# Shorter engine waits around attention: mask by minimum, deferred attention tail inside the following branch phase, earlier gate setup, PSUM bank and engine rebalancing

A Trainium2 kernel in raw Bass for eight cores, reviewed for correctness before it was run.

## The reference

~~~python
import jax, jax.numpy as jnp
from jax import lax
import numpy as np
D_MODEL = 2048
BATCH = 8
SEQ = 2048
DEPTH = 1
GM_WIDTH = 2048
CHUNK = 128
GM_GROUPS = 16
GM_GROUP_DIM = GM_WIDTH // GM_GROUPS
MLA_HEADS = 16
Q_LORA = 512
KV_LORA = 256
QK_NOPE = 128
QK_ROPE = 64
V_HEAD = 128
ROPE_THETA = 10000.0
Q_BLOCK = 128
D_FF = 5632
CONV_W = 3
EPS = 1e-6
N_MOD = 6
IN_SIZES = (GM_WIDTH, GM_WIDTH, Q_LORA, KV_LORA, QK_ROPE, D_MODEL, D_MODEL)
IN_COLS = sum(IN_SIZES)
IN_SPLITS = tuple(int(s) for s in np.cumsum(IN_SIZES)[:-1])
kernel_name = "hybrid_gmlp_mla_convffn_block"
def rmsnorm(x, g):
    xf = x.astype(jnp.float32)
    y = xf * lax.rsqrt(jnp.mean(xf * xf, axis=-1, keepdims=True) + EPS)
    return (y * g.astype(jnp.float32)).astype(x.dtype)
def layernorm(x, g, b):
    xf = x.astype(jnp.float32)
    mu = jnp.mean(xf, axis=-1, keepdims=True)
    var = jnp.mean(jnp.square(xf - mu), axis=-1, keepdims=True)
    y = (xf - mu) * lax.rsqrt(var + EPS)
    return (y * g.astype(jnp.float32) + b.astype(jnp.float32)).astype(x.dtype)
def rope_tables(positions, dtype):
    inv = ROPE_THETA ** (-jnp.arange(0, QK_ROPE, 2, dtype=jnp.float32) / QK_ROPE)
    ang = positions.astype(jnp.float32)[..., None] * inv
    return jnp.cos(ang).astype(dtype), jnp.sin(ang).astype(dtype)
def apply_rope(x, cos, sin):
    x1, x2 = jnp.split(x, 2, axis=-1)
    return jnp.concatenate([x1 * cos - x2 * sin, x2 * cos + x1 * sin], axis=-1)
def gmlp_spatial_gating(u, v, ln_g, ln_b, w_s, b_s):
    B, S, _ = v.shape
    v = layernorm(v, ln_g, ln_b)
    v = v.reshape(B, S // CHUNK, CHUNK, GM_GROUPS, GM_GROUP_DIM)
    mask = jnp.tril(jnp.ones((CHUNK, CHUNK), dtype=w_s.dtype))
    mixed = jnp.einsum('bnpgd,gqp->bnqgd', v, w_s * mask) + b_s.T[None, None, :, :, None]
    return u * mixed.reshape(B, S, GM_WIDTH)
def mla_attention(q_lat, kv_lat, k_pe, positions, q_norm_g, w_uq, kv_norm_g, w_ukv):
    B, S, _ = q_lat.shape
    q = (rmsnorm(q_lat, q_norm_g) @ w_uq).reshape(B, S, MLA_HEADS, QK_NOPE + QK_ROPE)
    kv = (rmsnorm(kv_lat, kv_norm_g) @ w_ukv).reshape(B, S, MLA_HEADS, QK_NOPE + V_HEAD)
    q_nope, q_pe = q[..., :QK_NOPE], q[..., QK_NOPE:]
    k_nope, v = kv[..., :QK_NOPE], kv[..., QK_NOPE:]
    cos, sin = rope_tables(positions, q.dtype)
    q_pe = apply_rope(q_pe, cos[:, :, None], sin[:, :, None])
    k_pe = apply_rope(k_pe, cos, sin)
    q = jnp.concatenate([q_nope, q_pe], axis=-1)
    k = jnp.concatenate([k_nope, jnp.broadcast_to(k_pe[:, :, None], (B, S, MLA_HEADS, QK_ROPE))], axis=-1)
    scale = (QK_NOPE + QK_ROPE) ** -0.5
    n_blocks = S // Q_BLOCK
    q_blocks = q.reshape(B, n_blocks, Q_BLOCK, MLA_HEADS, QK_NOPE + QK_ROPE).transpose(1, 0, 2, 3, 4)
    key_pos = jnp.arange(S)
    def attend(args):
        qb, i = args
        s = jnp.einsum('bqhd,bkhd->bhqk', qb, k).astype(jnp.float32) * scale
        q_pos = i * Q_BLOCK + jnp.arange(Q_BLOCK)
        causal = key_pos[None, :] <= q_pos[:, None]
        s = jnp.where(causal[None, None], s, -1e30)
        p = jax.nn.softmax(s, axis=-1).astype(v.dtype)
        return jnp.einsum('bhqk,bkhd->bqhd', p, v)
    o = lax.map(attend, (q_blocks, jnp.arange(n_blocks)))
    return o.transpose(1, 0, 2, 3, 4).reshape(B, S, MLA_HEADS * V_HEAD)
def causal_dwconv(h, w, b):
    S = h.shape[1]
    hp = jnp.pad(h, ((0, 0), (CONV_W - 1, 0), (0, 0)))
    return sum(w[k] * hp[:, k:k + S] for k in range(CONV_W)) + b
def setup_inputs(seed: int = 0) -> dict:
    key = jax.random.key(seed)
    ks = jax.random.split(key, 32)
    f32 = jnp.float32
    nrm = lambda k, shape, s: jax.random.normal(k, shape, f32) * s
    gain = lambda k, n: 1.0 + 0.02 * jax.random.normal(k, (n,), f32)
    offset = jax.random.randint(ks[2], (BATCH, 1), 0, 4096, dtype=jnp.int32)
    positions = (jnp.arange(SEQ, dtype=jnp.int32)[None, :] + offset).astype(jnp.int32)
    return {
        "x": nrm(ks[0], (BATCH, SEQ, D_MODEL), 1.0),
        "c": nrm(ks[1], (BATCH, D_MODEL), 1.0),
        "positions": positions,
        "w_ada": nrm(ks[3], (D_MODEL, N_MOD * D_MODEL), 0.5 * D_MODEL ** -0.5),
        "b_ada": nrm(ks[4], (N_MOD * D_MODEL,), 0.01),
        "pre_norm1_g": gain(ks[5], D_MODEL),
        "w_in": nrm(ks[6], (D_MODEL, IN_COLS), D_MODEL ** -0.5),
        "gm_ln_g": gain(ks[7], GM_WIDTH),
        "gm_ln_b": nrm(ks[8], (GM_WIDTH,), 0.01),
        "gm_w_s": nrm(ks[9], (GM_GROUPS, CHUNK, CHUNK), CHUNK ** -0.5),
        "gm_b_s": 1.0 + 0.02 * jax.random.normal(ks[10], (GM_GROUPS, CHUNK), f32),
        "w_branch_a": nrm(ks[11], (GM_WIDTH, D_MODEL), GM_WIDTH ** -0.5),
        "q_norm_g": gain(ks[12], Q_LORA),
        "w_uq": nrm(ks[13], (Q_LORA, MLA_HEADS * (QK_NOPE + QK_ROPE)), Q_LORA ** -0.5),
        "kv_norm_g": gain(ks[14], KV_LORA),
        "w_ukv": nrm(ks[15], (KV_LORA, MLA_HEADS * (QK_NOPE + V_HEAD)), KV_LORA ** -0.5),
        "w_branch_b": nrm(ks[16], (MLA_HEADS * V_HEAD, D_MODEL), (MLA_HEADS * V_HEAD) ** -0.5),
        "w_out": nrm(ks[17], (D_MODEL, D_MODEL), D_MODEL ** -0.5),
        "post_norm1_g": gain(ks[18], D_MODEL),
        "pre_norm2_g": gain(ks[19], D_MODEL),
        "w_up": nrm(ks[20], (D_MODEL, 2 * D_FF), D_MODEL ** -0.5),
        "conv_w": nrm(ks[21], (CONV_W, 2 * D_FF), CONV_W ** -0.5),
        "conv_b": nrm(ks[22], (2 * D_FF,), 0.01),
        "w_down": nrm(ks[23], (D_FF, D_MODEL), D_FF ** -0.5),
        "post_norm2_g": gain(ks[24], D_MODEL),
    }
def reference(x, c, positions, w_ada, b_ada, pre_norm1_g, w_in, gm_ln_g, gm_ln_b, gm_w_s, gm_b_s,
              w_branch_a, q_norm_g, w_uq, kv_norm_g, w_ukv, w_branch_b, w_out, post_norm1_g,
              pre_norm2_g, w_up, conv_w, conv_b, w_down, post_norm2_g):
    B = x.shape[0]
    mod = (jax.nn.silu(c) @ w_ada + b_ada).reshape(B, N_MOD, D_MODEL)
    shift1, scale1, gate1 = mod[:, None, 0], mod[:, None, 1], mod[:, None, 2]
    shift2, scale2, gate2 = mod[:, None, 3], mod[:, None, 4], mod[:, None, 5]
    for _ in range(DEPTH):
        h = rmsnorm(x, pre_norm1_g) * (1.0 + scale1) + shift1
        z = h @ w_in
        u, v, q_lat, kv_lat, k_pe, g_a, g_b = jnp.split(z, IN_SPLITS, axis=-1)
        y_a = gmlp_spatial_gating(jax.nn.gelu(u), jax.nn.gelu(v), gm_ln_g, gm_ln_b, gm_w_s, gm_b_s) @ w_branch_a
        y_b = mla_attention(q_lat, kv_lat, k_pe, positions, q_norm_g, w_uq, kv_norm_g, w_ukv) @ w_branch_b
        merged = jax.nn.sigmoid(g_a) * y_a + jax.nn.sigmoid(g_b) * y_b
        x = x + gate1 * rmsnorm(merged @ w_out, post_norm1_g)
        h = rmsnorm(x, pre_norm2_g) * (1.0 + scale2) + shift2
        up = causal_dwconv(h @ w_up, conv_w, conv_b)
        gate_h, val_h = jnp.split(up, 2, axis=-1)
        ffn = (jax.nn.silu(gate_h) * val_h) @ w_down
        x = x + gate2 * rmsnorm(ffn, post_norm2_g)
    return x
~~~

## The kernel before

This version passed the check below.

Parts that the change does not touch are left out, as marked.

~~~python
import numpy as np
import concourse.bass as bass
import concourse.mybir as mybir
from concourse.bass_utils import run_bass_kernel_spmd
F32 = mybir.dt.float32
BF16 = mybir.dt.bfloat16
I32 = mybir.dt.int32
AF = mybir.ActivationFunctionType
ALU = mybir.AluOpType
AX = mybir.AxisListType
SIZE = {F32: 4, I32: 4, BF16: 2}
D = 2048
S = 2048
KC = D // 128
NB = 2
NT = S // NB
NTT = NT // 128
EPS = 1e-6
D_FF = 5632
FC = D_FF // 128
DOWN_ROWS = [*range(33, 44), *range(0, 16), *range(27, 33), *range(16, 27)]
C_BADA, C_G1, C_G2, C_GP1, C_GP2, C_LNG, C_LNB, C_QG, C_KVG, C_C, C_CW, C_CB = (
    0, 96, 112, 128, 144, 160, 176, 192, 196, 198, 214, 478)
C_INV, C_SGN, C_NPI, C_NPS = 566, 567, 568, 569
NCOL = 570
# ... lines 26 to 30 left out
class Prog:
    ENG = ("pe", "act", "dve", "pool", "sp")
    def __init__(self, nc):
        self.nc = nc
        self.ops = {e: [] for e in self.ENG}
        self.sems = {e: nc.alloc_semaphore("s_" + e) for e in self.ENG}
# ... lines 37 to 43 left out
    def dsem(self, name):
        if name not in self.dsems:
            s = self.nc.alloc_semaphore("d_" + name)
# ... lines 47 to 139 left out
    def wait_stores(self, eng, names):
        waits = [(self.dsem(n), self.dcnt[self.dsem(n)]) for n in names]
        self.ops[eng].append((waits, None, None))
    def emit(self):
        nc, ops, semobj = self.nc, self.ops, self.semobj
# ... lines 145 to 169 left out
class WPool:
    def __init__(self, P, nc, nslots, elems):
        self.P = P
        self.slots = [nc.alloc_sbuf_tensor("wslot%d" % i, [128, elems], BF16) for i in range(nslots)]
# ... lines 174 to 176 left out
        self.live = 1
    def declare(self, tag, src, kc, ncols):
        self.plan.append((tag, src, kc, ncols))
    def _issue(self, i):
        tag, src, kc, ncols = self.plan[i]
        s = i % len(self.slots)
        dst = self.slots[s][:, 0:kc * ncols].rearrange("p (k o) -> p k o", k=kc)
        self.P.dma("pool", "w%d" % s, lambda e, dst=dst, src=src: e.dma_start(out=dst, in_=src), writes=[dst])
    def next(self, tag):
        i = self.cur
        assert self.plan[i][0] == tag, (self.plan[i][0], tag)
        while self.issued < min(len(self.plan), i + 1 + len(self.slots) - self.live):
            self._issue(self.issued)
            self.issued += 1
# ... lines 191 to 194 left out
O_U, O_V, O_QL, O_KVL, O_KPE, O_GA, O_GB = 0, 2048, 4096, 4608, 4864, 4928, 6976
SCALE = float(192 ** -0.5)
PI = float(np.pi)
def build():
    nc = bass.Bass("TRN2", target_bir_lowering=False)
    P = Prog(nc)
    dt = lambda name, shape, ty, kind: nc.dram_tensor(name, shape, ty, kind=kind).ap()
# ... lines 202 to 217 left out
    gg_d = nc.dram_tensor("gg_scr", [2, D], F32).ap()
    k_d = nc.dram_tensor("k_scr", [16, 128, NT], BF16).ap()
    v_d = nc.dram_tensor("v_scr", [16, 128, 8 * 129], BF16).ap()
    wm_d = nc.dram_tensor("wm_scr", [128, 2048], BF16).ap()
    cg_d = nc.dram_tensor("cg_scr", [128, 2048], F32).ap()
    h1_d = nc.dram_tensor("h1_scr", [NTT, 128, KC * 128], BF16).ap()
    sb = lambda name, shape, ty: nc.alloc_sbuf_tensor("sb_" + name, shape, ty)
    cols = sb("cols", [128, NCOL], F32)
    modc = sb("modc", [128, 96], F32)
    prm = sb("prm", [128, 4, KC], F32)
    scb = sb("scb", [128, KC], BF16)
    ident = sb("ident", [128, 128], BF16)
    ones = sb("ones", [128, 128], BF16)
    stat = sb("stat", [128, 256], F32)
    epsc = sb("epsc", [128, 1], F32)
    onef = sb("onef", [128, 1], F32)
    scf = sb("scf", [128, KC], F32)
    halo = sb("halo", [128, 2 * FC, 2], F32)
    big = sb("big", [128, 32768], BF16)
    mrg = sb("mrg", [128, KC, NT], BF16)
    scr = sb("scr", [128, 12304], BF16)
    xtr = sb("xtr", [128, 10272], BF16)
    kvgT = sb("kvgT", [128, 2, S], BF16)
    kpe_dup = sb("kpe_dup", [128, S], BF16)
    ps = [nc.alloc_psum_tensor("ps%d" % i, [128, 512], F32) for i in range(8)]
    wp = WPool(P, nc, 3, KC * 512)
    hT = big[:, 0:16384].rearrange("p (n k q) -> p n k q", n=NTT, k=KC)
# ... lines 245 to 252 left out
    tmpb = [scr[:, 10240:10752], scr[:, 11264:11776]]
    tmpf = [scr[:, 10240:11264].bitcast(F32), scr[:, 11264:12288].bitcast(F32)]
    sqb = [scr[:, 0:512], scr[:, 512:1024]]
    posi = scr[:, 2048:4096].bitcast(I32)
# ... lines 257 to 259 left out
    Qr = [[oT[:, 14, :], oT[:, 15, :]], [scr[:, 2048:3072], scr[:, 3072:4096]]]
    ptx = sb("ptx", [128, 1024], BF16)
    ptile = [scr[:, 8208 + 512 * k:8208 + 512 * (k + 1)] for k in range(4)] + [ptx[:, 0:512], ptx[:, 512:1024]]
    ons = [scr[:, a:a + 512].rearrange("p (s d) -> p s d", s=4) for a in (10256, 11792)]
    rt1 = scr[:, 10768:11792].bitcast(F32)
    qgT = xtr[:, 0:4096].rearrange("p (c t) -> p c t", c=4)
    cos2 = xtr[:, 4096:5120]
    sin_s = xtr[:, 5120:6144]
    KV = ((scr[:, 4096:6144], scr[:, 6144:8208].rearrange("p (k d) -> p k d", k=16)),
          (xtr[:, 6144:8192], xtr[:, 8192:10256].rearrange("p (k d) -> p k d", k=16)))
    gg1b = xtr[:, 0:4096].bitcast(F32)
    acca = [xtr[:, 8224:9248].bitcast(F32), xtr[:, 9248:10272].bitcast(F32)]
    y1 = big[:, :].bitcast(F32).rearrange("p (n o) -> p n o", n=8)
    upb = []
# ... lines 274 to 277 left out
    y2b = scr[:, 0:8192].bitcast(F32).rearrange("p (n o) -> p n o", n=8)
    y2c = xtr[:, 0:8192].bitcast(F32).rearrange("p (n o) -> p n o", n=8)
    x1p = ([xtr[:, 8192:10240].bitcast(F32), scr[:, 10240:12288].bitcast(F32), scr[:, 8192:10240].bitcast(F32),
            xtr[:, 0:2048].bitcast(F32), xtr[:, 2048:4096].bitcast(F32)],
           [kvgT[:, 0, :].bitcast(F32), kvgT[:, 1, :].bitcast(F32), kpe_dup[:, :].bitcast(F32)])
    y2q = ptx[:, :].bitcast(F32)
    xs1 = [scr[:, 0:4096].bitcast(F32), scr[:, 4096:8192].bitcast(F32)]
    xn1 = [scr[:, 8192:10240], xtr[:, 0:2048]]
    hs1 = [xtr[:, 2048:4096].rearrange("p (k q) -> p k q", k=KC), xtr[:, 4096:6144].rearrange("p (k q) -> p k q", k=KC)]
    gg2c = [scr[:, 8192:9216].bitcast(F32), scr[:, 9216:10240].bitcast(F32)]
    def gT(f):
# ... lines 289 to 292 left out
        return scr[:, 10240 + (f - 42) * NT:10240 + (f - 41) * NT]
    rot = {"n": 0, "lo": 4, "cnt": 4}
    def gbank():
        b = rot["lo"] + rot["n"] % rot["cnt"]
        rot["n"] += 1
        return ps[b][:, :]
    prot = {"n": 0}
    def pbank():
        b = 1 + prot["n"] % 7
        prot["n"] += 1
        return ps[b][:, :]
    def mm(out, pairs, reads):
        def go(e):
# ... lines 306 to 309 left out
    def act(out, in_, func, reads=(), writes=(), **kw):
        extra = [kw[k] for k in ("scale", "bias") if k in kw and not isinstance(kw[k], float)]
        acc = [kw["accum_out"]] if "accum_out" in kw else []
        P.op("act", lambda e: e.activation(out=out, in_=in_, func=func, **kw),
             reads=[in_] + extra + list(reads), writes=[out] + acc + list(writes))
    def tt(out, in0, in1, op, eng="dve"):
        P.op(eng, lambda e: e.tensor_tensor(out=out, in0=in0, in1=in1, op=op), reads=[in0, in1], writes=[out])
    def ts(out, in0, s1, s2, op0, op1=None, eng="dve"):
        extra = [s for s in (s1, s2) if s is not None and not isinstance(s, float)]
        kw = {} if op1 is None else {"op1": op1}
        P.op(eng, lambda e: e.tensor_scalar(out=out, in0=in0, scalar1=s1, scalar2=s2, op0=op0, **kw),
             reads=[in0] + extra, writes=[out])
    def stt(out, in0, s, in1, op0, op1):
        extra = [] if isinstance(s, float) else [s]
        P.op("dve", lambda e: e.scalar_tensor_tensor(out=out, in0=in0, scalar=s, in1=in1, op0=op0, op1=op1),
             reads=[in0, in1] + extra, writes=[out])
    def copy(out, in_, eng="dve"):
        P.op(eng, lambda e: e.tensor_copy(out=out, in_=in_), reads=[in_], writes=[out])
    def recip(out, in_):
# ... lines 329 to 331 left out
    def consts(plan):
        if plan:
            return
        P.op("pool", lambda e: e.memset(epsc[:, :], EPS), writes=[epsc[:, :]])
        P.op("pool", lambda e: e.memset(ones[:, :], 1.0), writes=[ones[:, :]])
        P.dma("sp", "cols", lambda e: e.dma_start(out=cols[:, :], in_=cols_d), writes=[cols[:, :]])
        f = xtr[:, 0:256].bitcast(F32)
        P.op("pool", lambda e: e.memset(f, 1.0), writes=[f])
        P.op("pool", lambda e: e.affine_select(out=f, in_=f, pattern=[[-1, 128]], compare_op=ALU.is_equal, fill=0.0,
                                               base=0, channel_multiplier=1), reads=[f], writes=[f])
        copy(ident[:, :], f, "pool")
        P.op("pool", lambda e: e.memset(halo[:, :, :], 0.0), writes=[halo[:, :, :]])
        P.op("pool", lambda e: e.memset(onef[:, :], 1.0), writes=[onef[:, :]])
        act(scb[:, :], cols[:, C_C:C_C + KC], AF.Silu)
        act(scf[:, :], cols[:, C_C:C_C + KC], AF.Silu)
    def ada(plan, j):
        if plan:
            wp.declare(("ada", j), wsrc(w_ada_d, j), KC, 512)
            return
        wv = wp.next(("ada", j))
        out = gbank()
# ... lines 353 to 358 left out
        P.op("pe", go, reads=[wv, scb[:, :]], writes=[out])
        tt(modc[:, 4 * j:4 * j + 4], out[:, 0:4], cols[:, C_BADA + 4 * j:C_BADA + 4 * j + 4], ALU.add)
    bgq = []
    def bg(n):
        while n > 0 and bgq:
            bgq.pop(0)()
            n -= 1
    def ada_bg(plan, j):
# ... lines 367 to 371 left out
        def piece(kc):
            s = scf[:, kc:kc + 1]
            if kc == 0:
                ts(acc, wv[:, 0, :], s, None, ALU.mult)
            else:
                stt(acc, wv[:, kc, :], s, acc, ALU.mult, ALU.add)
        def total():
# ... lines 379 to 381 left out
                    ins = e.matmul(out[:, oc:oc + 1], lhsT=acc[:, oc * 128:(oc + 1) * 128], rhs=onef[:, 0:1], start=True, stop=True)
                return ins
            P.op("pe", go, reads=[acc, onef[:, :]], writes=[out])
            tt(modc[:, 4 * j:4 * j + 4], out[:, 0:4], cols[:, C_BADA + 4 * j:C_BADA + 4 * j + 4], ALU.add)
        bgq.extend([lambda kc=kc: piece(kc) for kc in range(KC)])
        bgq.extend([lambda: None] * 4 + [total])
    def mod_in(sl):
        c = 16 + 48 * sl
        stt(prm[:, 2 * sl, :], modc[:, c:c + KC], 1.0, cols[:, C_G1 + 16 * sl:C_G1 + 16 * sl + KC], ALU.add, ALU.mult)
    def mod_gate(sl):
        c = 32 + 48 * sl
        out = prm[:, 2 * sl + 1, :]
        tt(out, modc[:, c:c + KC], cols[:, C_GP1 + 16 * sl:C_GP1 + 16 * sl + KC], ALU.mult)
        bank = gbank()
        f, rows = xtr[:, 7968:8224].bitcast(F32), xtr[0:16, 7712:7968].bitcast(F32)
        P.op("pool", lambda e: e.memset(f, 1.0), writes=[f])
        P.op("pool", lambda e: e.affine_select(out=f, in_=f, pattern=[[-1, 128]], compare_op=ALU.is_equal, fill=0.0,
                                               base=0, channel_multiplier=1), reads=[f], writes=[f])
        P.op("pe", lambda e: e.transpose(out=bank[0:16, 0:128], in_=out, identity=f), reads=[out, f], writes=[bank])
        copy(rows, bank[0:16, 0:128])
        P.dma("sp", "gg", lambda e: e.dma_start(out=gg_d[sl:sl + 1, :].rearrange("o (k p) -> (o k) p", p=128), in_=rows),
              reads=[rows], writes=[("gg", sl)])
    def gscale(sl, kc):
        return prm[:, 2 * sl, kc:kc + 1]
    def gshift(sl, kc):
        return modc[:, 48 * sl + kc:48 * sl + kc + 1]
    def rstd(out, sq, n):
        act(out, sq, AF.Sqrt, scale=1.0 / n, bias=epsc[:, 0:1])
        recip(out, out)
    def turn(src, b, sl, dst):
        for half in range(2):
            pv = ps[2 * b + half][:, :].bitcast(BF16)
            def tr(e, half=half, pv=pv):
                for k in range(8):
                    kc = half * 8 + k
                    ins = e.transpose(out=pv[:, k * 128:(k + 1) * 128], in_=src[:, kc * 128:(kc + 1) * 128], identity=ident[:, :])
                return ins
            P.op("pe", tr, reads=[src, ident[:, :]], writes=[pv])
            for k in range(8):
                kc = half * 8 + k
# ... lines 422 to 429 left out
    def rows_norm(b, xs, xn):
        sq, rs = stat[:, 2 * b:2 * b + 1], stat[:, 2 * b + 1:2 * b + 2]
        act(xn[b], xs[b], AF.Square, accum_out=sq)
        rstd(rs, sq, D)
        ts(xn[b], xs[b], rs, None, ALU.mult)
    def opening(plan):
        if not plan:
            load_x(0, 0, x_d)
            load_x(1, 128, x_d)
        for j in range(8):
# ... lines 440 to 446 left out
            for half in range(2):
                pv = ps[2 * b + half][:, :].bitcast(BF16)
                src = xn[b][:, half * 1024:(half + 1) * 1024]
                def tr(e, pv=pv, src=src):
                    for k in range(8):
                        ins = e.transpose(out=pv[:, k * 128:(k + 1) * 128], in_=src[:, k * 128:(k + 1) * 128], identity=ident[:, :])
# ... lines 453 to 481 left out
    def gmlp_load(plan, blk):
# ... lines 483 to 485 left out
        if blk == 1:
            P.dma("sp", "wml", lambda e: e.dma_start(out=scr[:, 0:2048], in_=wm_d), reads=[("wm",)], writes=[WmT])
            P.dma("sp", "cgl", lambda e: e.dma_start(out=cgf, in_=cg_d), reads=[("cg",)], writes=[Cg])
            return
        P.dma("pool", "wm", lambda e: e.dma_start(out=WmT, in_=wsT_d), writes=[WmT])
        P.op("pool", lambda e: e.affine_select(out=WmT, in_=WmT, pattern=[[0, 16], [1, 128]], compare_op=ALU.is_ge,
                                               fill=0.0, base=0, channel_multiplier=-1), reads=[WmT], writes=[WmT])
        P.dma("sp", "bs", lambda e: e.dma_start(out=bsb.rearrange("p g q -> p (g q)"), in_=bs_d.partition_broadcast(128)),
              writes=[bsb])
    def gmlp_setup(plan):
        if plan:
            return
        for q4 in range(4):
            out = ps[q4][:, :]
            def go(e, q4=q4, out=out):
                for k in range(4):
# ... lines 502 to 509 left out
        P.dma("sp", "cgs", lambda e: e.dma_start(out=cg_d, in_=cgf), reads=[Cg], writes=[("cg",)])
    def banks(lo, cnt):
        rot["lo"], rot["cnt"] = lo, cnt
    def vphase(plan, blk):
        banks(4, 4)
        for j in range(4):
            if plan:
                wp.declare(("v", blk, j), wsrc(w_uv_d, 4 + j), KC, 512)
            else:
                wp.live = 2 if blk == 0 else 1
                wv = wp.next(("v", blk, j))
                for n in range(8):
# ... lines 522 to 529 left out
                    out = gbank()
                    h = hT[:, n, :, :]
                    mm(out, [(h[:, kc, :], wv[:, kc, :]) for kc in range(KC)], [wv, h])
                    av = A3[:, n, j * 512:(j + 1) * 512]
                    c = 128 + 4 * n + j
                    act(av, out, AF.Gelu_apprx_tanh, accum_out=stat[:, c:c + 1])
                    act(out, av, AF.Square, accum_out=stat[:, c + 32:c + 33])
                    if j == 3 and n % 4 == 3:
                        ln_stats(n // 4)
                    if j == 3 and n >= 5:
                        mix(n - 5)
            if blk == 0 and j in (1, 2):
                ada_bg(plan, 7 + j)
    def ln_stats(b):
        s1, s2, mu, var, rsd, nb = [stat[:, 192 + 8 * k + 4 * b:196 + 8 * k + 4 * b] for k in range(6)]
        for s, c in ((s1, 128), (s2, 160)):
            part = stat[:, c + 16 * b:c + 16 * b + 16].rearrange("p (n j) -> p n j", n=4)
            P.op("dve", lambda e, s=s, part=part: e.tensor_reduce(out=s.unsqueeze(2), in_=part, axis=AX.X, op=ALU.add),
                 reads=[part], writes=[s])
        ts(mu, s1, 1.0 / 2048, None, ALU.mult)
        tt(var, mu, mu, ALU.mult)
        stt(var, s2, 1.0 / 2048, var, ALU.mult, ALU.subtract)
        act(rsd, var, AF.Sqrt, scale=1.0, bias=epsc[:, 0:1])
        recip(rsd, rsd)
        stt(nb, mu, -1.0, rsd, ALU.mult, ALU.mult)
    def mix(n):
        rsd, nb = stat[:, 224 + n:225 + n], stat[:, 232 + n:233 + n]
        ts(A3[:, n, :], A3[:, n, :], rsd, nb, ALU.mult, ALU.add)
        for q4 in range(4):
            out = ps[q4][:, :]
            def go(e, q4=q4, out=out):
                for k in range(4):
# ... lines 562 to 566 left out
        for q4 in range(4):
            o = A4[:, n, 4 * q4:4 * q4 + 4, :].rearrange("p g q -> p (g q)")
            if q4 % 2 == 0:
                act(o, ps[q4][:, :], AF.Copy)
            else:
                copy(o, ps[q4][:, :])
    def uphase(plan, blk):
        for j in range(4):
            if plan:
                wp.declare(("u", blk, j), wsrc(w_uv_d, j), KC, 512)
            else:
                wp.live = 2 if blk == 0 else 1
                wv = wp.next(("u", blk, j))
                banks(*((4, 4) if j == 0 else (0, 8)))
                cells = [(oc, t) for t in range(2) for oc in range(4)]
                for i, (oc, t) in enumerate(cells):
                    g = j * 4 + oc
                    if blk == 0:
                        bg(3)
                    elif j in (1, 2) and i % 2 == 0:
                        bg(1)
                    if blk == 0 and g == 12 and t == 1:
                        ahead_load(0)
                    out, h = gbank(), hT[:, 4 * t:4 * t + 4, :, :]
                    tb = tmpb[i % 2]
                    mm(out, [(wv[:, kc, oc * 128:(oc + 1) * 128], h[:, :, kc, :]) for kc in range(KC)], [wv, h])
                    act(tb, out, AF.Gelu_apprx_tanh)
                    if j == 0 and i < 5:
                        mix(i + 3)
                    av = A4[:, 4 * t:4 * t + 4, g, :]
                    stt(av, av, cols[:, C_LNG + g:C_LNG + g + 1], Cg[:, g:g + 1, :].broadcast_to([128, 4, 128]), ALU.mult, ALU.add)
                    tt(av, tb.rearrange("p (n q) -> p n q", n=4), av, ALU.mult)
            if blk == 0 and j in (0, 2):
                ada_bg(plan, 10 + j // 2)
    def branch(plan, blk, which):
        banks(*((4, 4) if blk == 0 and which == "a" else (0, 8)))
        w_d = w_ag_d if which == "a" else w_bg_d
        for j in range(8):
            if plan:
                wp.declare((which, blk, j), wsrc(w_d, j), KC, 512)
            else:
                wp.live = 2 if blk == 0 else 1
                wv = wp.next((which, blk, j))
                ahead = blk == 0 and which == "a"
                if ahead:
                    if j + 1 < NTT:
                        ahead_load(j + 1)
                    rows_norm(j % 2, xs1, xn1)
                for oc in range(2):
                    o = j * 2 + oc
                    for t in range(2):
                        bg(6)
                        if ahead and oc == 1 and t == 1:
                            ahead_turn(j)
                        pg, py = gbank(), gbank()
                        tf = tmpf[t]
                        h = hT[:, 4 * t:4 * t + 4, :, :]
                        mm(pg, [(wv[:, kc, 256 + oc * 128:256 + (oc + 1) * 128], h[:, :, kc, :]) for kc in range(KC)], [wv, h])
                        act(tf, pg, AF.Sigmoid)
                        src = [A4[:, 4 * t:4 * t + 4, g, :] if which == "a" else oT[:, g, t * 512:(t + 1) * 512] for g in range(16)]
                        mm(py, [(wv[:, g, oc * 128:(oc + 1) * 128], src[g]) for g in range(16)], [wv] + src)
                        mo = mrg[:, o, t * 512:(t + 1) * 512]
                        if which == "a":
                            tt(mo, py, tf, ALU.mult)
                        else:
                            tt(tf, py, tf, ALU.mult)
                            tt(mo, mo, tf, ALU.add)
            if blk == 0 and j % 2 == 0:
                ada_bg(plan, (12 if which == "a" else 16) + j // 2)
    def rope_tables(T0):
        P.dma("sp", "posi", lambda e: e.dma_start(out=posi, in_=pos_d[:, T0:T0 + NT].partition_broadcast(128)), writes=[posi])
        copy(angf, posi)
        ts(angf, angf, cols[:, C_INV:C_INV + 1], None, ALU.mult)
        HI = 6.28125
        LO = float(2 * np.pi - 6.28125)
        ts(targ, angf, float(1 / (2 * np.pi)), None, ALU.mult)
        copy(posi, targ)
        copy(targ, posi)
        stt(angf, targ, -HI, angf, ALU.mult, ALU.add)
        stt(angf, targ, -LO, angf, ALU.mult, ALU.add)
        ts(angf, angf, -PI, PI, ALU.max, ALU.min)
        act(sin_s, angf, AF.Sin)
        ts(targ, angf, PI / 2, 2 * PI, ALU.is_gt, ALU.mult)
        stt(targ, angf, PI / 2, targ, ALU.add, ALU.subtract)
        ts(targ, targ, -PI, PI, ALU.max, ALU.min)
        act(cos2, targ, AF.Sin)
    def latents(plan, blk):
        banks(4, 4)
        T0 = blk * NT
        wblk = []
        wp.live = 2
        for j in range(2):
            if plan:
                wp.declare(("lat", blk, j), wsrc(w_lat_d, j), KC, 512)
            else:
                wblk.append(wp.next(("lat", blk, j)))
        wp.live = 1
        if plan:
            return
        wq, wk = wblk
        for t in range(2):
            h = hT[:, 4 * t:4 * t + 4, :, :]
            tsl = slice(t * 512, (t + 1) * 512)
            asl = slice(T0 + t * 512, T0 + (t + 1) * 512)
            def norm(nch, w, gcol, dst, bank, tf, n):
                def total(c):
                    P.op("pe", lambda e: e.matmul(bank, lhsT=ones[:, :], rhs=sqb[c % 2], start=(c == 0), stop=(c == nch - 1)),
                         reads=[ones[:, :], sqb[c % 2]], writes=[bank])
                for c in range(nch):
                    out = gbank()
                    mm(out, [(w[:, kc, c * 128:(c + 1) * 128], h[:, :, kc, :]) for kc in range(KC)], [w, h])
                    act(sqb[c % 2], out, AF.Square)
                    act(dst(c), out, AF.Copy, scale=cols[:, gcol + c:gcol + c + 1])
                    if c >= 1:
                        total(c - 1)
                total(nch - 1)
                act(tf, bank, AF.Sqrt, scale=1.0 / n, bias=epsc[:, 0:1])
                recip(tf, tf)
                for c in range(nch):
                    tt(dst(c), dst(c), tf, ALU.mult)
            norm(4, wq, C_QG, lambda c: qgT[:, c, tsl], ps[2][:, :], tmpf[0], 512)
            norm(2, wk, C_KVG, lambda c: kvgT[:, c, asl], ps[3][:, :], tmpf[1], 256)
            if t == 0:
                rope_tables(T0)
            pr_, psw = gbank(), gbank()
            for out, c0 in ((pr_, 256), (psw, 384)):
                mm(out, [(wk[:, kc, c0:c0 + 128], h[:, :, kc, :]) for kc in range(KC)], [wk, h])
            stt(tmpf[0], pr_, cols[:, C_SGN + 1:C_SGN + 2], cos2[:, tsl], ALU.mult, ALU.mult)
            stt(tmpf[1], psw, cols[:, C_SGN:C_SGN + 1], sin_s[:, tsl], ALU.mult, ALU.mult)
            tt(kpe_dup[:, asl], tmpf[0], tmpf[1], ALU.add)
    def attention(plan, blk):
        T0 = blk * NT
# ... lines 699 to 705 left out
        for i in range(2):
            one = KV[i][1][:, :, 128:129]
            P.op("pool", lambda e, one=one: e.memset(one, 1.0), writes=[one])
        wcur = {}
        rot["lo"], rot["cnt"] = 2, 6
        def weights(pr):
            if pr not in wcur:
                w = wp.next(("pair", blk, pr))[:, 0, :]
                wcur[pr] = [w[:, a:b].rearrange("p (k o) -> p k o", k=k) for a, b, k in
# ... lines 715 to 723 left out
        def gen(h):
            pr, hd = h // 2, h % 2
            Kh, Vh = KV[hd]
            dsl = slice(hd * 128, (hd + 1) * 128)
            def nope(t):
                qn = weights(pr)[0]
                out, q = gbank(), qgT[:, :, t * 512:(t + 1) * 512]
                mm(out, [(qn[:, c, dsl], q[:, c, :]) for c in range(4)], [qn, q])
                copy(QnT[hd][:, t * 512:(t + 1) * 512], out)
            def rope(t):
                tsl = slice(t * 512, (t + 1) * 512)
                q = qgT[:, :, tsl]
                out, w = gbank(), weights(pr)[1]
                mm(out, [(w[:, c, :], q[:, c, :]) for c in range(4)], [w, q])
                for i in range(2):
                    p0 = slice(64 * i, 64 * i + 64)
                    tt(Qr[pr % 2][i][0:64, tsl], out[p0, :], cos2[p0, tsl], ALU.mult)
                    tt(Qr[pr % 2][i][64:128, tsl], out[p0, :], sin_s[p0, tsl], ALU.mult)
            def keys(kt):
                kn = weights(pr)[2]
                out, kv = gbank(), kvgT[:, :, kt * 512:(kt + 1) * 512]
                mm(out, [(kn[:, c, dsl], kv[:, c, :]) for c in range(2)], [kn, kv])
                copy(Kh[:, kt * 512:(kt + 1) * 512], out)
            def values(kt):
                assert over[0] >= h - 2
                vv = weights(pr)[3]
                out, kv = gbank(), kvgT[:, :, kt * 512:(kt + 1) * 512]
                def go(e):
                    for i in range(4):
                        for c in range(2):
                            ins = e.matmul(out[:, i * 128:(i + 1) * 128], lhsT=kv[:, c, i * 128:(i + 1) * 128], rhs=vv[:, c, dsl],
                                           start=(c == 0), stop=(c == 1))
                    return ins
                P.op("pe", go, reads=[vv, kv], writes=[out])
                act(Vh[:, 4 * kt:4 * kt + 4, 0:128], out.rearrange("p (i d) -> p i d", i=4), AF.Copy)
            work = [lambda t=t: nope(t) for t in range(2)]
            if hd == 0:
                work += [lambda t=t: rope(t) for t in range(2)]
            own = range(T0 // 512, nk512)
            K0, V0 = Kh[:, 0:NT], Vh[:, 0:8, :].rearrange("p k d -> p (k d)")
            if blk == 0:
                for kt in own:
                    work += [lambda kt=kt: keys(kt), lambda kt=kt: values(kt)]
                work.append(lambda: (move("ks%d" % hd, k_d[h], K0, ("k", h), True), move("vs%d" % hd, v_d[h], V0, ("v", h), True)))
            else:
                work = [lambda: move("kl%d" % hd, k_d[h], K0, ("k", h), False)] + work + [lambda kt=kt: keys(kt) for kt in own]
                work += [lambda: move("vl%d" % hd, v_d[h], V0, ("v", h), False)] + [lambda kt=kt: values(kt) for kt in own]
            return work
        pend, late = [], []
        hold = [0]
        po = [ps[0][:, :], ps[1][:, :]]
        def scores(h, t, kb, qa, k):
            hd = h % 2
# ... lines 777 to 780 left out
            ks = slice(kb * 128, (kb + 1) * 128)
            Kh, Qh, Rh = KV[hd][0][:, ks], QnT[hd][:, qsl], Qr[h // 2 % 2][hd][:, qsl]
            kp = kpe_dup[:, ks]
            def go(e):
                e.matmul(out[:, c0:512], lhsT=Kh, rhs=Qh, start=True, stop=False)
                return e.matmul(out[:, c0:512], lhsT=kp, rhs=Rh, start=False, stop=True)
            P.op("pe", go, reads=[Kh, kp, Qh, Rh], writes=[out])
            act(pt[:, c0:512], out[:, c0:512], AF.Exp, scale=SCALE)
            if i >= 0:
                d = pt[:, c0:c0 + 128]
                P.op("pool", lambda e: e.affine_select(out=d, in_=d, pattern=[[1, 128]], compare_op=ALU.is_ge, fill=0.0,
                                                       base=0, channel_multiplier=-1), reads=[d], writes=[d])
            return pt, max(i, 0)
        def attend(h, t, kb, nkb, pt, s0):
            v = KV[h % 2][1][:, kb, :]
            def go(e):
                for s in range(s0, 4):
                    ins = e.matmul(po[s // 2][:, s % 2 * 256:s % 2 * 256 + 129], lhsT=pt[:, s * 128:(s + 1) * 128], rhs=v,
                                   start=(kb == 0 and s % 2 == 0), stop=(kb == nkb - 4 + s), skip_group_check=True)
                return ins
            P.op("pe", go, reads=[pt[:, s0 * 128:512], v], writes=po)
            if kb == nkb - 1:
                for b in range(2):
                    o3 = po[b].rearrange("p (s c) -> p s c", s=2)
                    rs = stat[:, 48 + 2 * b:50 + 2 * b]
                    recip(rs.unsqueeze(2), o3[:, :, 128:129])
                    tt(ons[t][:, 2 * b:2 * b + 2, :], o3[:, :, 0:128], rs.unsqueeze(2).broadcast_to([128, 2, 128]), ALU.mult)
                late.append([6, lambda: turn_o(h, t)])
                if t == 1:
                    over[0] = h
        def turn_o(h, t):
# ... lines 812 to 816 left out
            P.op("pe", go, reads=[ons[t][:, :, :], ident[:, :]], writes=[out])
            copy(oT[:, h, t * 512:(t + 1) * 512], out)
        def drain():
            if hold[0] > 0:
                hold[0] -= 1
                return
            for _ in range(2):
                if len(pend) > 3 and hold[0] == 0:
                    ent = pend.pop(0)
                    attend(*ent)
                    if ent[2] == ent[3] - 1:
                        hold[0] = 2
        def step():
            for ent in late:
                ent[0] -= 1
            while late and late[0][0] <= 0:
                late.pop(0)[1]()
        wp.live = 2
        for w in gen(0):
            w()
        k = 0
        for h in range(16):
# ... lines 839 to 841 left out
            for t in range(2):
                qa = (T0 + 512 * t) // 128
                nkb = qa + 4
                for kb in range(nkb):
                    pt, s0 = scores(h, t, kb, qa, k)
                    k += 1
                    pend.append((h, t, kb, nkb, pt, s0))
                    drain()
                    step()
                    done += 1
                    while nxt and len(nxt) > (steps - 2 - done) * total / steps:
                        nxt.pop(0)()
            while nxt:
                nxt.pop(0)()
            if blk == 0 and h % 4 == 3:
                ada(False, 20 + h // 4)
        wp.live = 1
        while pend:
            attend(*pend.pop(0))
        while late:
            late.pop(0)[1]()
        rot["lo"], rot["cnt"] = 4, 4
    def sumsq(bank, c):
        act(bank, bank, AF.Square, accum_out=stat[:, c:c + 1])
    def row_rstd(c, n):
        rs = stat[:, c:c + 1]
        part = stat[:, c:c + n]
        P.op("dve", lambda e: e.tensor_reduce(out=rs, in_=part, axis=AX.X, op=ALU.add), reads=[part], writes=[rs])
        rstd(rs, rs, D)
        return rs
    def load_gg1(plan):
        if not plan:
            P.dma("sp", "gg1", lambda e: e.dma_start(out=gg1b, in_=gg_d[0:1, :].partition_broadcast(128)),
                  reads=[("gg", 0)], writes=[gg1b])
    def wout_phase(plan, blk):
        T0 = blk * NT
        banks(4, 4)
        wv = [None] * 4
        for j in range(4):
            if plan:
# ... lines 882 to 884 left out
        def part(j, n):
            out, m = gbank(), mrg[:, :, n * 128:(n + 1) * 128]
            mm(out, [(m[:, kc, :], wv[j][:, kc, :]) for kc in range(KC)], [wv[j], m])
            tt(y1[:, n, j * 512:(j + 1) * 512], out, gg1b[:, j * 512:(j + 1) * 512], ALU.mult)
            sumsq(out, 64 + 4 * n + j)
        xs3 = [scr[:, 0:4096].bitcast(F32), xtr[:, 4096:8192].bitcast(F32), scr[:, 4096:8192].bitcast(F32)]
        def load(n):
            xb = xs3[n % 3]
# ... lines 893 to 916 left out
        def turn2(n, pb):
            for half in range(2):
                pv = ps[2 * pb + half][:, :].bitcast(BF16)
                src = xn[n % 2][:, half * 1024:(half + 1) * 1024]
                def tr(e, pv=pv, src=src):
                    for k in range(8):
                        ins = e.transpose(out=pv[:, k * 128:(k + 1) * 128], in_=src[:, k * 128:(k + 1) * 128], identity=ident[:, :])
# ... lines 924 to 1003 left out
    def ffn_down(plan, blk):
# ... lines 1005 to 1015 left out
        for oq in range(4):
# ... lines 1017 to 1041 left out
            for q in range(4):
# ... lines 1043 to 1046 left out
                for n in range(NTT):
                    out = ps[n][:, :]
                    part(out, wv, n, 11 * q, 11)
                    if q == 3:
                        tt(y2(blk, oq, n), out, gc, ALU.mult)
                        sumsq(out, 64 + 4 * n + oq)
                if oq == 3 and q == 1:
                    for n in range(5):
                        ahead_fetch(n)
                if oq == 3 and q == 2:
                    for n in range(5, NTT):
                        ahead_fetch(n)
                    for k in range(2):
                        x1_load(blk, k)
        if not plan:
            rs, part8 = stat[:, 104:112], stat[:, 64:96].rearrange("p (n j) -> p n j", n=NTT)
            P.op("dve", lambda e: e.tensor_reduce(out=rs.unsqueeze(2), in_=part8, axis=AX.X, op=ALU.add), reads=[part8], writes=[rs])
# ... lines 1064 to 1087 left out
        P.dma("sp", "so%d" % b, lambda e: e.dma_start(out=d, in_=buf), reads=[buf], writes=[("out", blk, k)])
        if k + 2 < 2 * NTT:
            x1_load(blk, k + 2)
    def all_phases(plan):
        consts(plan)
        opening(plan)
        for blk in range(NB):
            vphase(plan, blk)
            uphase(plan, blk)
            branch(plan, blk, "a")
            if blk == 0 and not plan:
                mod_gate(0)
            latents(plan, blk)
            attention(plan, blk)
            load_gg1(plan)
            if blk == 0 and not plan:
                mod_gate(1)
            branch(plan, blk, "b")
            if blk == 0 and not plan:
                bg(99)
                mod_in(1)
            rest = wout_phase(plan, blk)
            ffn_up(plan, blk, rest)
            ffn_down(plan, blk)
    all_phases(True)
    all_phases(False)
    P.wait_stores("sp", ["st0", "st1", "st2", "so0", "so1", "so2", "so3", "so4"])
# ... lines 1115 to 1179 left out
~~~

## The change

The change aims to keep the PE busy across phase boundaries and to take work off GpSimd and the critical path. The causal mask becomes a constant bf16 tile applied with a VectorE minimum. The last attention blocks and output turns are returned as `ending`, which the next branch calls after its first gate matmul and sigmoid. The identity for `mod_gate` is prepared earlier, the second `mod_gate` moves behind branch b, `latents` rotates over six banks, and some PSUM evacuations change engine.

~~~diff
--- before.py
+++ after.py
@@ -231,8 +231,9 @@
     stat = sb("stat", [128, 256], F32)
     epsc = sb("epsc", [128, 1], F32)
     onef = sb("onef", [128, 1], F32)
     scf = sb("scf", [128, KC], F32)
+    causal = sb("causal", [128, 128], BF16)
     halo = sb("halo", [128, 2 * FC, 2], F32)
     big = sb("big", [128, 32768], BF16)
     mrg = sb("mrg", [128, KC, NT], BF16)
     scr = sb("scr", [128, 12304], BF16)
@@ -339,8 +340,13 @@
         P.op("pool", lambda e: e.memset(f, 1.0), writes=[f])
         P.op("pool", lambda e: e.affine_select(out=f, in_=f, pattern=[[-1, 128]], compare_op=ALU.is_equal, fill=0.0,
                                                base=0, channel_multiplier=1), reads=[f], writes=[f])
         copy(ident[:, :], f, "pool")
+        m = xtr[:, 256:512].bitcast(F32)
+        P.op("pool", lambda e: e.memset(m, 3.0e38), writes=[m])
+        P.op("pool", lambda e: e.affine_select(out=m, in_=m, pattern=[[1, 128]], compare_op=ALU.is_ge, fill=0.0,
+                                               base=0, channel_multiplier=-1), reads=[m], writes=[m])
+        copy(causal[:, :], m, "pool")
         P.op("pool", lambda e: e.memset(halo[:, :, :], 0.0), writes=[halo[:, :, :]])
         P.op("pool", lambda e: e.memset(onef[:, :], 1.0), writes=[onef[:, :]])
         act(scb[:, :], cols[:, C_C:C_C + KC], AF.Silu)
         act(scf[:, :], cols[:, C_C:C_C + KC], AF.Silu)
@@ -387,17 +393,19 @@
         bgq.extend([lambda: None] * 4 + [total])
     def mod_in(sl):
         c = 16 + 48 * sl
         stt(prm[:, 2 * sl, :], modc[:, c:c + KC], 1.0, cols[:, C_G1 + 16 * sl:C_G1 + 16 * sl + KC], ALU.add, ALU.mult)
+    def mod_gate_ready():
+        f = xtr[:, 7968:8224].bitcast(F32)
+        P.op("pool", lambda e: e.memset(f, 1.0), writes=[f])
+        P.op("pool", lambda e: e.affine_select(out=f, in_=f, pattern=[[-1, 128]], compare_op=ALU.is_equal, fill=0.0,
+                                               base=0, channel_multiplier=1), reads=[f], writes=[f])
     def mod_gate(sl):
         c = 32 + 48 * sl
         out = prm[:, 2 * sl + 1, :]
         tt(out, modc[:, c:c + KC], cols[:, C_GP1 + 16 * sl:C_GP1 + 16 * sl + KC], ALU.mult)
         bank = gbank()
         f, rows = xtr[:, 7968:8224].bitcast(F32), xtr[0:16, 7712:7968].bitcast(F32)
-        P.op("pool", lambda e: e.memset(f, 1.0), writes=[f])
-        P.op("pool", lambda e: e.affine_select(out=f, in_=f, pattern=[[-1, 128]], compare_op=ALU.is_equal, fill=0.0,
-                                               base=0, channel_multiplier=1), reads=[f], writes=[f])
         P.op("pe", lambda e: e.transpose(out=bank[0:16, 0:128], in_=out, identity=f), reads=[out, f], writes=[bank])
         copy(rows, bank[0:16, 0:128])
         P.dma("sp", "gg", lambda e: e.dma_start(out=gg_d[sl:sl + 1, :].rearrange("o (k p) -> (o k) p", p=128), in_=rows),
               reads=[rows], writes=[("gg", sl)])
@@ -535,10 +543,10 @@
                     act(av, out, AF.Gelu_apprx_tanh, accum_out=stat[:, c:c + 1])
                     act(out, av, AF.Square, accum_out=stat[:, c + 32:c + 33])
                     if j == 3 and n % 4 == 3:
                         ln_stats(n // 4)
-                    if j == 3 and n >= 5:
-                        mix(n - 5)
+                    if j == 3 and n >= 6:
+                        mix(n - 6)
             if blk == 0 and j in (1, 2):
                 ada_bg(plan, 7 + j)
     def ln_stats(b):
         s1, s2, mu, var, rsd, nb = [stat[:, 192 + 8 * k + 4 * b:196 + 8 * k + 4 * b] for k in range(6)]
@@ -590,17 +598,19 @@
                     out, h = gbank(), hT[:, 4 * t:4 * t + 4, :, :]
                     tb = tmpb[i % 2]
                     mm(out, [(wv[:, kc, oc * 128:(oc + 1) * 128], h[:, :, kc, :]) for kc in range(KC)], [wv, h])
                     act(tb, out, AF.Gelu_apprx_tanh)
+                    if j == 0 and i == 0:
+                        mix(2)
                     if j == 0 and i < 5:
                         mix(i + 3)
                     av = A4[:, 4 * t:4 * t + 4, g, :]
                     stt(av, av, cols[:, C_LNG + g:C_LNG + g + 1], Cg[:, g:g + 1, :].broadcast_to([128, 4, 128]), ALU.mult, ALU.add)
                     tt(av, tb.rearrange("p (n q) -> p n q", n=4), av, ALU.mult)
             if blk == 0 and j in (0, 2):
                 ada_bg(plan, 10 + j // 2)
-    def branch(plan, blk, which):
-        banks(*((4, 4) if blk == 0 and which == "a" else (0, 8)))
+    def branch(plan, blk, which, before=None):
+        banks(*((4, 4) if blk == 0 and which == "a" else (2, 6) if before else (0, 8)))
         w_d = w_ag_d if which == "a" else w_bg_d
         for j in range(8):
             if plan:
                 wp.declare((which, blk, j), wsrc(w_d, j), KC, 512)
@@ -622,8 +632,12 @@
                         tf = tmpf[t]
                         h = hT[:, 4 * t:4 * t + 4, :, :]
                         mm(pg, [(wv[:, kc, 256 + oc * 128:256 + (oc + 1) * 128], h[:, :, kc, :]) for kc in range(KC)], [wv, h])
                         act(tf, pg, AF.Sigmoid)
+                        if before:
+                            before()
+                            before = None
+                            banks(0, 8)
                         src = [A4[:, 4 * t:4 * t + 4, g, :] if which == "a" else oT[:, g, t * 512:(t + 1) * 512] for g in range(16)]
                         mm(py, [(wv[:, g, oc * 128:(oc + 1) * 128], src[g]) for g in range(16)], [wv] + src)
                         mo = mrg[:, o, t * 512:(t + 1) * 512]
                         if which == "a":
@@ -650,9 +664,9 @@
         stt(targ, angf, PI / 2, targ, ALU.add, ALU.subtract)
         ts(targ, targ, -PI, PI, ALU.max, ALU.min)
         act(cos2, targ, AF.Sin)
     def latents(plan, blk):
-        banks(4, 4)
+        banks(2, 6)
         T0 = blk * NT
         wblk = []
         wp.live = 2
         for j in range(2):
@@ -683,10 +697,10 @@
                 act(tf, bank, AF.Sqrt, scale=1.0 / n, bias=epsc[:, 0:1])
                 recip(tf, tf)
                 for c in range(nch):
                     tt(dst(c), dst(c), tf, ALU.mult)
-            norm(4, wq, C_QG, lambda c: qgT[:, c, tsl], ps[2][:, :], tmpf[0], 512)
-            norm(2, wk, C_KVG, lambda c: kvgT[:, c, asl], ps[3][:, :], tmpf[1], 256)
+            norm(4, wq, C_QG, lambda c: qgT[:, c, tsl], ps[0][:, :], tmpf[0], 512)
+            norm(2, wk, C_KVG, lambda c: kvgT[:, c, asl], ps[1][:, :], tmpf[1], 256)
             if t == 0:
                 rope_tables(T0)
             pr_, psw = gbank(), gbank()
             for out, c0 in ((pr_, 256), (psw, 384)):
@@ -742,9 +756,13 @@
             def keys(kt):
                 kn = weights(pr)[2]
                 out, kv = gbank(), kvgT[:, :, kt * 512:(kt + 1) * 512]
                 mm(out, [(kn[:, c, dsl], kv[:, c, :]) for c in range(2)], [kn, kv])
-                copy(Kh[:, kt * 512:(kt + 1) * 512], out)
+                o = Kh[:, kt * 512:(kt + 1) * 512]
+                if kt == 0:
+                    act(o, out, AF.Copy)
+                else:
+                    copy(o, out)
             def values(kt):
                 assert over[0] >= h - 2
                 vv = weights(pr)[3]
                 out, kv = gbank(), kvgT[:, :, kt * 512:(kt + 1) * 512]
@@ -754,9 +772,13 @@
                             ins = e.matmul(out[:, i * 128:(i + 1) * 128], lhsT=kv[:, c, i * 128:(i + 1) * 128], rhs=vv[:, c, dsl],
                                            start=(c == 0), stop=(c == 1))
                     return ins
                 P.op("pe", go, reads=[vv, kv], writes=[out])
-                act(Vh[:, 4 * kt:4 * kt + 4, 0:128], out.rearrange("p (i d) -> p i d", i=4), AF.Copy)
+                o, src = Vh[:, 4 * kt:4 * kt + 4, 0:128], out.rearrange("p (i d) -> p i d", i=4)
+                if blk == 0:
+                    act(o, src, AF.Copy)
+                else:
+                    copy(o, src)
             work = [lambda t=t: nope(t) for t in range(2)]
             if hd == 0:
                 work += [lambda t=t: rope(t) for t in range(2)]
             own = range(T0 // 512, nk512)
@@ -787,10 +809,9 @@
             P.op("pe", go, reads=[Kh, kp, Qh, Rh], writes=[out])
             act(pt[:, c0:512], out[:, c0:512], AF.Exp, scale=SCALE)
             if i >= 0:
                 d = pt[:, c0:c0 + 128]
-                P.op("pool", lambda e: e.affine_select(out=d, in_=d, pattern=[[1, 128]], compare_op=ALU.is_ge, fill=0.0,
-                                                       base=0, channel_multiplier=-1), reads=[d], writes=[d])
+                tt(d, d, causal[:, :], ALU.min)
             return pt, max(i, 0)
         def attend(h, t, kb, nkb, pt, s0):
             v = KV[h % 2][1][:, kb, :]
             def go(e):
@@ -855,13 +876,14 @@
                 nxt.pop(0)()
             if blk == 0 and h % 4 == 3:
                 ada(False, 20 + h // 4)
         wp.live = 1
-        while pend:
-            attend(*pend.pop(0))
-        while late:
-            late.pop(0)[1]()
-        rot["lo"], rot["cnt"] = 4, 4
+        def ending():
+            while pend:
+                attend(*pend.pop(0))
+            while late:
+                late.pop(0)[1]()
+        return ending
     def sumsq(bank, c):
         act(bank, bank, AF.Square, accum_out=stat[:, c:c + 1])
     def row_rstd(c, n):
         rs = stat[:, c:c + 1]
@@ -1093,17 +1115,21 @@
         opening(plan)
         for blk in range(NB):
             vphase(plan, blk)
             uphase(plan, blk)
+            if blk == 0 and not plan:
+                mod_gate_ready()
             branch(plan, blk, "a")
             if blk == 0 and not plan:
                 mod_gate(0)
             latents(plan, blk)
-            attention(plan, blk)
+            ending = attention(plan, blk)
             load_gg1(plan)
             if blk == 0 and not plan:
+                mod_gate_ready()
+            branch(plan, blk, "b", ending)
+            if blk == 0 and not plan:
                 mod_gate(1)
-            branch(plan, blk, "b")
             if blk == 0 and not plan:
                 bg(99)
                 mod_in(1)
             rest = wout_phase(plan, blk)
~~~

## The check

The check is the build for the chip, then a run in the instruction-level simulator with its race detector on. The run must end, and the outputs must be finite and agree with the reference within bounds. The ways it can end:

A. it passes
B. a data race: two accesses to the same memory (SBUF, PSUM or DRAM) that nothing orders, a PSUM bank conflict among them
C. a semaphore race: a wait that different increments can meet, or an increment or clear that is not ordered with a wait and can change what the wait sees
D. deadlock or hang: instructions wait on each other for ever, whether the build finds the cycle, the simulator stops, or the run times out
E. NaN or inf turns up in an output or on the way
F. wrong values: finite, but they differ from the reference by more than the check allows
G. a read of memory that was never written or still holds another tile's data, or an access out of bounds
H. the build refuses the kernel: no space, an operand or instruction that the hardware rules do not allow, or a check of the builder such as low-precision accumulation
I. the chip stops the program with an error

## The review, before the run

**Least trusted: `ending` runs after the first sigmoid of branch b.** Before the change, every `attend` was emitted before the branch touched its scratch. Now the order is `act(tf, pg, AF.Sigmoid)`, then `before()`. At j=0, oc=0, t=0, `tf = tmpf[0] = scr[:, 10240:11264]`.

The probability tiles are `scr[:, 8208 + 512 * k:8208 + 512 * (k + 1)]` for k in 0..3, so `ptile[3]` is `scr[:, 9744:10256]`. The two overlap in columns 10240:10256, which are the last 16 query columns of `ptile[3]`.

Whether `ptile[3]` is still pending follows from `drain`:
- In block 0 a head has 4 + 8 scores. The t=0 group's last entry is attended at t=1, kb=2, which sets `hold` to 2.
- kb=3 and kb=4 only queue. At kb=5 six entries drop to four, at kb=6 five drop to three, and at kb=7 four drop to three.
- Every head ends in this state, so `pend` holds kb 5, 6 and 7 of head 15.
- `k` runs from 0 to 191. The indexing line is hidden, but six tiles and up to six pending entries imply `k % 6`. Then 189, 190 and 191 map to tiles 3, 4 and 5, so kb=5 lives in `ptile[3]`.
- Its `s0` is 1, so `attend` reads `pt[:, 128:512]`, clobbered columns included.
- In block 1, 28 × 16 = 448 scores leave k = 445..447, which map to tiles 1, 2 and 3. kb=15 is in `ptile[3]` with `s0 = 3` and again reads the last 128 columns.

The emission order places the sigmoid write before the PE read. Dependency tracking therefore makes the read wait for the wrong data, and no race is reported.

The 16 bf16 columns now hold eight fp32 sigmoids per partition. The odd columns hold upper halves, which are plausible finite values. The even columns hold low mantissa halves, essentially random bf16 bits. About one in 256 has an all-ones exponent. With 128 × 8 of them per block, about four are NaN or inf. One is enough to poison a query row of `po`, its reciprocal, `ons`, `oT`, `merged` and the output. Without one, the rows would still be wrong.

**The other scratch at that boundary.** `ons[0]` (10256:10768) also lies under `tmpf[0]`. The t=0 turn gets count 6 at kb=2 and is emitted by the `step` at kb=7, so it is gone in time. `ons[1]` (11792:12304) misses `tmpf[0]`. Its overlap with `tmpf[1]` comes after `ending`.

**`mod_gate_ready` for gate 1.** `f = xtr[:, 7968:8224]` covers the K tail of head parity 1 and V columns 0:32 of kb=0. Block 0 uses only 1024 keys, and the pending attends read V for kb 5..7. Safe. Branch b's `acca` starts at 8224, so `f` survives until `mod_gate(1)`. In branch a, the visible users of `xtr` also stay off `f`.

**`load_gg1` before `ending`.** It overwrites `qgT`, which in attention only `nope` and `rope` read. Both are fully emitted. Safe.

**PSUM.** `po` is `ps[0]` and `ps[1]`. Branch b rotates over 2..7 until `before()` is done, then over 0..7. One late turn cannot wrap onto the `py` bank. In `latents` the sums move to banks 0 and 1 while `gbank` uses 2..7. Safe.

**Mask.** `3.0e38` is finite in bf16 and exp is non-negative, so the minimum keeps or zeroes. The predicate q − p ≥ 0 is unchanged. Safe.

**`mix` order.** Tiles 0 and 1 run in `vphase`, 2 and 3 at i=0 before the first `stt`, and 7 at i=4 before the first t=1 use. Safe.

**Space.** `causal` adds 256 bytes per partition. The visible allocations come to about 212.5 kB against about 212,800 bytes. Tight, but it fits if the hidden lines are only views.

**bgq and weights.** `bgq` is empty at branch b's first cell, and `ending` needs no weight slot. The planning pass shows no change in declaration order.

Chances: A 6%, B 4%, C 1%, D 3%, E 69%, F 13%, G 2%, H 2%, I 0%.

Forecast: E

## The result

The version produced NaN or inf.

~~~text
NonfiniteError: sb_scr has 6 nan elements, 0.03662109375%
~~~

## The repair

A later version passed the same check. Against the failing version:

~~~diff
--- before.py
+++ after.py
@@ -626,23 +626,25 @@
                     o = j * 2 + oc
                     for t in range(2):
                         bg(6)
                         if ahead and oc == 1 and t == 1:
                             ahead_turn(j)
                         pg, py = gbank(), gbank()
                         tf = tmpf[t]
                         h = hT[:, 4 * t:4 * t + 4, :, :]
                         mm(pg, [(wv[:, kc, 256 + oc * 128:256 + (oc + 1) * 128], h[:, :, kc, :]) for kc in range(KC)], [wv, h])
-                        act(tf, pg, AF.Sigmoid)
                         if before:
                             before()
                             before = None
+                            if blk == 0:
+                                mod_gate_ready()
                             banks(0, 8)
+                        act(tf, pg, AF.Sigmoid)
                         src = [A4[:, 4 * t:4 * t + 4, g, :] if which == "a" else oT[:, g, t * 512:(t + 1) * 512] for g in range(16)]
                         mm(py, [(wv[:, g, oc * 128:(oc + 1) * 128], src[g]) for g in range(16)], [wv] + src)
                         mo = mrg[:, o, t * 512:(t + 1) * 512]
                         if which == "a":
                             tt(mo, py, tf, ALU.mult)
                         else:
                             tt(tf, py, tf, ALU.mult)
                             tt(mo, mo, tf, ALU.add)
             if blk == 0 and j % 2 == 0:
@@ -1118,20 +1120,18 @@
             uphase(plan, blk)
             if blk == 0 and not plan:
                 mod_gate_ready()
             branch(plan, blk, "a")
             if blk == 0 and not plan:
                 mod_gate(0)
             latents(plan, blk)
             ending = attention(plan, blk)
             load_gg1(plan)
-            if blk == 0 and not plan:
-                mod_gate_ready()
             branch(plan, blk, "b", ending)
             if blk == 0 and not plan:
                 mod_gate(1)
             if blk == 0 and not plan:
                 bg(99)
                 mod_in(1)
             rest = wout_phase(plan, blk)
             ffn_up(plan, blk, rest)
             ffn_down(plan, blk)
~~~

## Which parts matter

Each of these was run through the same check:

- only the part of the repair at lines 635 to 635 (from `act(tf, pg, AF.Sigmoid)`) of the failing version: gave wrong values ("output 0 (8, 2048, 2048): relative error 3.793e-01 (under 2e-2 is asked for); farthest at (4, 1450, 702): -4.512703895568848 for 2.0620763301849365")
- only the part of the repair at lines 639 to 640 (from `banks(0, 8)`) of the failing version: produced NaN or inf, as before
- only the part of the repair at lines 1127 to 1128 (from `if blk == 0 and not plan:`) of the failing version: produced NaN or inf, as before
- the repair without its part at lines 635 to 635 (from `act(tf, pg, AF.Sigmoid)`) of the failing version: produced NaN or inf, as before
- the repair without its part at lines 1127 to 1128 (from `if blk == 0 and not plan:`) of the failing version: passed the check

## Why

**The fault.** The failing version emits the first sigmoid of branch b before the tail of attention:

`act(tf, pg, AF.Sigmoid)`
`if before:`
`before()`

At j = 0, oc = 0, t = 0, `tf` is `tmpf[0]`, which is `scr[:, 10240:11264]` seen as fp32. The fourth probability tile, `ptile[3]`, is `scr[:, 9744:10256]`. They share columns 10240:10256, which are columns 496:512 of the tile.

**Why that tile is still needed.** Counting `drain` through block 0, every head ends with its t = 1 entries kb = 5, 6 and 7 in `pend`. Head 15 leaves them for `ending`. Block 0 computes 12 × 16 = 192 score tiles, so these have k = 189, 190 and 191. With six tiles used in turn, kb = 5 lies in `ptile[3]`. The line that indexes `ptile` is left out, so the turn order is inferred.

Its `s0` is 1, so `attend` multiplies `pt[:, s * 128:(s + 1) * 128]` for s = 1, 2 and 3. Only the s = 3 slice holds clobbered columns. Dependency tracking follows emission order. The read duly waits for the sigmoid and gets its bytes, so no race is reported.

**The message.** Six elements at 0.03662109375% give a total of 16384, which is 128 × 128. That is the size of one `lhsT` slice. The 16 clobbered columns hold eight fp32 values in each of 128 partitions, so 1024 low halves are read as bf16. About one bit pattern in 256 has an all-ones exponent, so roughly four NaN or inf are expected, against six NaN seen. NaN already spread through `po` would fill whole rows of `ons`, not six elements. The tool therefore most likely stopped at the operand read.

**The repair.** Moving the sigmoid below `before()` is the cure. The pending attends are now emitted first, so the sigmoid waits until they have read. `pg` keeps its value meanwhile, since the tail uses banks 0 and 1 and further `gbank` banks of the six.

The runs agree:
- Keeping the early sigmoid while applying the rest still gave NaN.
- Deleting it alone removed the NaN but gave a relative error of 3.793e-01, because then no branch has a sigmoid at all.
- Inserting only the later lines (639 to 640) gave NaN, since the early write remained.

**`mod_gate_ready`.** Removing the early call alone changed nothing. The repair that kept the early call passed, so its write to `xtr[:, 7968:8224]` does not visibly harm the tail's V reads. In that run the later call rebuilt `f`. By the visible code, nothing in `ending` or branch b writes those columns. The smallest fix would be the sigmoid move alone (not run).

**Not settled.** The message does not say which block raised it. By the same count block 1 has the overlap too: its kb = 15 falls at k = 447, in `ptile[3]`, with `s0` = 3.

## On a chip

It would do harm on a chip: the sigmoid really replaces sixteen columns of probabilities before the PE reads them, so some query rows would come out wrong or NaN, quite possibly with no error raised. This rests on the code's emission order and the overlapping slices; no chip run is shown.

## The review in hindsight

The forecast was right. The deciding step was to treat the new order, `act(tf, pg, AF.Sigmoid)` before `before()`, as a question of which scratch the deferred tail still reads. Comparing `scr[:, 10240:11264]` with `scr[:, 9744:10256]` gave sixteen shared columns, and counting `drain` and `k` put a pending entry in that tile in both blocks.

Looking at fp32 bytes through a bf16 view then separated NaN from merely wrong values: about four bad patterns were predicted per block, and six NaN were reported. The review also noted that emission order makes the read wait for the sigmoid, which speaks against a race report on that pair.

It followed the NaN on through `po`, `ons` and the output, whereas the tool's count fits the stationary operand itself, one step earlier. That does not alter the letter. Its finding that the early `mod_gate_ready` is safe for the tail is supported by the passing run that kept that call.

## What to carry to other kernels

When work is deferred past a phase boundary, list every buffer the deferred part still reads and compare its column range with everything the next phase writes before the deferred call, down to the last few columns. Automatic dependency tracking orders accesses as emitted; it does not notice that a write now stands before a read it should follow, so a clean race report is no evidence that the emitted order is the intended one. Where the overlapping views differ in dtype, as fp32 over bf16 here, the low halves of the words can read as NaN.
